# A change to a kernel

A Trainium2 kernel in raw Bass. Each change is traced through the code before it is run; then its result is given, and at the end why.

## The inputs

From the reference program:

~~~python
D_MODEL = 1024
BATCH = 1
SEQ = 128
DEPTH = 2
DEC_BATCH = 1
DEC_SEQ = 512
PAST_LEN = 128
GRID_W = 64
N_SSD = (DEPTH + 1) // 2
N_GDN = DEPTH // 2
CHUNK = 64
CONV_K = 3
EPS = 1e-6
SSD_INNER = 2 * D_MODEL
SSD_HEAD_DIM = 64
SSD_HEADS = SSD_INNER // SSD_HEAD_DIM
SSD_GROUPS = 4
SSD_HPG = SSD_HEADS // SSD_GROUPS
SSD_STATE = 128
SSD_GN = SSD_GROUPS * SSD_STATE
SSD_CONV_DIM = SSD_INNER + 2 * SSD_GN
SSD_PROJ = SSD_INNER + SSD_CONV_DIM + 2 * SSD_HEADS
GDN_HEADS = 8
GDN_DK = 128
GDN_DV = 256
GDN_QK = GDN_HEADS * GDN_DK
GDN_VW = GDN_HEADS * GDN_DV
GDN_CONV_DIM = 2 * GDN_QK + GDN_VW
GDN_PROJ = GDN_CONV_DIM + GDN_VW + 4 * GDN_HEADS
PEER_HEADS = 8
N_KEYS = 128
N_EXPERTS = N_KEYS * N_KEYS
PEER_TOPK = 16
PEER_DKEY = 256
PEER_HALF = PEER_DKEY // 2
PEER_BLOCK = 128
kernel_name = "bidir_ssd_deltanet_peer_diffusion_step"
~~~

The reference program's inputs, by name, type and shape:

~~~text
x_prompt: float32 [1, 128, 1024]
x_sample: float32 [1, 512, 1024]
c: float32 [1, 1024]
state_ssd_fwd: float32 [1, 1, 32, 64, 128]
state_ssd_bwd: float32 [1, 1, 32, 64, 128]
state_gdn_fwd: float32 [1, 1, 8, 128, 256]
state_gdn_bwd: float32 [1, 1, 8, 128, 256]
c_ctx: float32 [1024]
w_mod: float32 [2, 1024, 6144]
b_mod: float32 [2, 6144]
norm_mix_g: float32 [2, 1024]
norm_ffn_g: float32 [2, 1024]
ssd_w_in: float32 [1, 1024, 5184]
ssd_conv_w: float32 [1, 3, 3072]
ssd_conv_b: float32 [1, 3072]
ssd_dt_bias: float32 [1, 2, 32]
ssd_a_log: float32 [1, 2, 32]
ssd_d: float32 [1, 32]
ssd_norm_g: float32 [1, 2048]
ssd_w_out: float32 [1, 2048, 1024]
gdn_w_in: float32 [1, 1024, 6176]
gdn_conv_w: float32 [1, 3, 4096]
gdn_dt_bias: float32 [1, 2, 8]
gdn_a_log: float32 [1, 2, 8]
gdn_norm_g: float32 [1, 256]
gdn_w_out: float32 [1, 2048, 1024]
peer_w_q: float32 [2, 1024, 2048]
peer_keys: float32 [2, 2, 8, 128, 128]
peer_u: float32 [2, 16384, 1024]
peer_v: float32 [2, 16384, 1024]
final_norm_g: float32 [1024]
~~~

## The kernel

This version passes the check below. Parts that the changes do not touch are left out, as marked.

~~~python
from contextlib import ExitStack
import concourse.bass as bass
import numpy as np
from concourse import mybir
ALU = mybir.AluOpType
ACT = mybir.ActivationFunctionType
AX = mybir.AxisListType
F32 = mybir.dt.float32
U32 = mybir.dt.uint32
F16 = mybir.dt.float16
F32R = mybir.dt.float32r
P = 128
# ... lines 13 to 16 left out
NC = T // P
# ... lines 18 to 27 left out
SG, SR, SP_, SN = 4, 8, 64, 128
SH = SG * SR
SXT = SR * SP_ // P
SCONV = SXT + 2
STILES = SCONV + SXT
SINNER = SH * SP_
GH, GDK, GDV = 8, 128, 256
GVT = GDV // P
GCONV = 2 + GVT
GTILES = GCONV + GVT
# ... lines 38 to 61 left out
class Slots:
    def __init__(self, sem, order):
        self.ready = [sem(f"psum{s}_ready") for s in range(NSLOT)]
        self.free = [sem(f"psum{s}_free") for s in range(NSLOT)]
        self.per = [0] * NSLOT
        self.at = {}
        for key, slot in order:
            self.at[key] = (slot, self.per[slot])
            self.per[slot] += 1
    def slot(self, key):
        return self.at[key][0]
# ... lines 73 to 79 left out
    def wait(self, engine, key, i=0):
        s, n = self.at[key]
        engine.wait_ge(self.ready[s], i * self.per[s] + n + 1)
# ... lines 83 to 92 left out
        self.ps = ctx.enter_context(nc.psum_tensor("psum", [P, NSLOT, SLOT], F32))
# ... lines 94 to 110 left out
def one(ap, i):
    return ap[:, bass.ds(i, 1)]
# ... lines 113 to 115 left out
def banked(slot):
    return slot.rearrange("p (b t) -> p b t", b=2)[:, :, 0:BANKED]
def three_passes(nc, slot, w, x, start, stop):
    out = banked(slot)
# ... lines 120 to 124 left out
def halves(ap):
    return ap.rearrange("p (b t) -> p b t", b=2)
# ... lines 127 to 146 left out
def modulation_phase(k):
# ... lines 148 to 150 left out
    with ExitStack() as ctx:
# ... lines 152 to 162 left out
        def _(sp):
# ... lines 164 to 167 left out
            with sp.Fori(0, N // 2) as i:
                for b in range(2):
                    sp.wait_ge(made[b], i + 1)
                    sp.dma_start(w[:, b], d["w_mod"][bass.ds(2 * i + b, 1)].rearrange("o p k n -> p (o k) n")
                                 ).then_inc(w_loaded[b], 16)
        @block.scalar
        def _(act):
            act.wait_ge(small, 32)
            nc.scalar.activation(silu[:], cond[:], ACT.Silu).then_inc(activated, 1)
# ... lines 177 to 193 left out
        def _(dve):
            dve.sem_inc(taken, 2)
            with dve.Fori(0, N // 2) as i:
                for b in range(2):
                    dve.wait_ge(made[b], i + 2)
                    nc.vector.tensor_copy(rows[:, bass.ds((2 * i + b) * 4 * P, 4 * P)], k.ps[0:2, b, 0:4 * P]
# ... lines 200 to 301 left out
def conv_taps(nc, out, slot, w0, w2):
    def add(shift, w):
        for _, lo, hi, at in PIECES:
# ... lines 305 to 307 left out
            last = nc.vector.scalar_tensor_tensor(to, slot[:, at + a - lo:at + b - lo], w, to, ALU.mult, ALU.add)
# ... lines 309 to 312 left out
def out_projection_phase(k, name, w_dram, src, tiles, layer):
    nc = k.nc
    with ExitStack() as ctx:
# ... lines 316 to 325 left out
        def _(sp):
            with sp.Fori(0, KT // 2) as i:
                for b in range(2):
                    sp.wait_ge(w_split, 2 * i + b + 1)
                    sp.dma_start(w[:, b], w_dram[bass.ds(2 * i + b, 1)].rearrange("o p k n -> p (o k) n")
# ... lines 331 to 362 left out
        def _(dve):
# ... lines 364 to 368 left out
            def add(n, b):
                dve.wait_ge(made, n + 3)
                for g, lo, hi, at in PIECES:
                    x = k.x[:, bass.ds(n, 1), lo:hi].rearrange("p o t -> p (o t)")
                    gate = k.mod[:, layer, 2, bass.ds(n, 1), g]
                    last = nc.vector.scalar_tensor_tensor(x, k.ps[:, b, at:at + hi - lo], gate, x, ALU.mult, ALU.add)
                last.then_inc(taken, 1)
            low(0, 0)
            for t in range(tiles):
                dve.wait_ge(src_hi_ready, t + 1)
                nc.vector.tensor_tensor(slo[:, t], src[:, t], shi[:, t].bitcast(F32), ALU.subtract
                                        ).then_inc(src_split, 1)
            low(1, 1)
            with dve.Fori(0, KT // 2 - 1) as i:
                for b in range(2):
                    low(2 * i + 2 + b, b)
                    add(2 * i + b, b)
            for n in range(KT - 2, KT):
                add(n, n % 2)
def mixer_input(k, ctx, layer):
    return [ctx.enter_context(k.nc.sbuf_tensor(f"mixer_in{layer}_{n}", [P, KT, T], F32R)) for n in ("hi", "lo")]
SDT, SDTA, SACS, SW, SDEC = range(5)
def ssd_steps_phase(k, stats):
    nc, d = k.nc, k.dram
    H2 = 2 * SH
    with ExitStack() as ctx:
        sb, sem = k.stage(ctx, "ssd_dt")
        w, bias, alog = sb("w", [P, KT, H2]), sb("bias", [P, H2]), sb("alog", [P, H2])
        e, u, l = (sb(n, [P, NC * H2]) for n in ("e", "u", "l"))
        loaded, made, raw, steps, neg_a = (sem(s) for s in ("loaded", "product_ready", "raw", "softplus", "minus_a"))
        dta_ready, sums, weighed = sem("dta_ready"), sem("sums_ready"), sem("exponents")
        dt = stats[:, SDT].rearrange("p c h -> p (c h)")
        block = ctx.enter_context(nc.Block())
        sum_ps = k.ps[:, 1, 0:NC * H2].rearrange("p (c h) -> p c h", h=H2)
        tot_ps = k.ps[:, 2, 0:NC * H2].rearrange("p (c h) -> p c h", h=H2)
        @block.sync
        def _(sp):
            sp.dma_start(w[:], d["ssd_w_dt"]).then_inc(loaded, 16)
            sp.dma_start(bias[:], d["ssd_dt_bias"]).then_inc(loaded, 16)
            sp.dma_start(alog[:], d["ssd_a_log"]).then_inc(loaded, 16)
        @block.tensor
        def _(pe):
            pe.wait_ge(loaded, 48)
            for c in range(NC):
                for t in range(KT):
                    last = nc.tensor.matmul(k.ps[:, 0, c * H2:(c + 1) * H2], k.h[:, t, c * P:(c + 1) * P], w[:, t],
                                            start=(t == 0), stop=(t == KT - 1))
            last.then_inc(made, 1)
            pe.wait_ge(dta_ready, 1)
            for i, tri in enumerate(("tri_f", "tri_b")):
                for c in range(NC):
                    nc.tensor.matmul(sum_ps[:, c, i * SH:(i + 1) * SH], k.c(tri),
                                     stats[:, SDTA, c, i * SH:(i + 1) * SH], start=True, stop=True)
            nc.tensor.matmul(k.ps[:, 2, 0:NC * H2], k.c("ones"), stats[:, SDTA].rearrange("p c h -> p (c h)"),
                             start=True, stop=True).then_inc(sums, 1)
        @block.scalar
        def _(act):
            act.wait_ge(loaded, 48)
            nc.scalar.activation(alog[:], alog[:], ACT.Exp).then_inc(neg_a, 1)
            act.wait_ge(raw, 1)
            softplus_steps(nc, act, "act", dt, e[:], u[:], l[:], steps)
            act.wait_ge(weighed, 1)
            nc.scalar.activation(stats[:, SW], stats[:, SW], ACT.Exp)
            nc.scalar.activation(stats[:, SDEC], tot_ps, ACT.Exp).then_inc(weighed, 1)
        @block.vector
        def _(dve):
            dve.wait_ge(loaded, 48)
            dve.wait_ge(made, 1)
            nc.vector.tensor_tensor(stats[:, SDT], k.ps[:, 0, 0:NC * H2].rearrange("p (c h) -> p c h", h=H2),
                                    bcast(bias[:], 1, [P, NC, H2]), ALU.add).then_inc(raw, 1)
            softplus_steps(nc, dve, "dve", dt, e[:], u[:], l[:], steps)
            dve.wait_ge(neg_a, 1)
            nc.vector.scalar_tensor_tensor(stats[:, SDTA], stats[:, SDT], -1.0, bcast(alog[:], 1, [P, NC, H2]),
                                           ALU.mult, ALU.mult).then_inc(dta_ready, 1)
            dve.wait_ge(sums, 1)
            nc.vector.tensor_copy(stats[:, SACS], sum_ps)
            dve.drain()
            nc.vector.tensor_tensor(stats[:, SW], tot_ps, stats[:, SACS], ALU.subtract).then_inc(weighed, 1)
            dve.wait_ge(weighed, 2)
            nc.vector.tensor_tensor(stats[:, SW], stats[:, SW], stats[:, SDT], ALU.mult)
def ssd_groups_phase(k, parts, stats, y):
    nc, d = k.nc, k.dram
    NW = 2
# ... lines 452 to 462 stand in the diff
        w = sb("w", [P, KT, P])
        whi, wlo = sb("w_hi", [P, NW, KT, P], F32R), sb("w_lo", [P, NW, KT, P], F32R)
        convw_all, convw = sb("convw_all", [P, SG, SCONV, 4]), sb("convw", [P, SCONV, 4])
        skip_all, skip = sb("skip_all", [P, SG, SXT]), sb("skip", [P, SXT])
        st = sb("stats", [P, 5, NC, 2, SR])
        xbc = sb("xbc", [P, SCONV, T])
        tok = sb("tok", [P, NC, (SXT + 1) * P])
        cb = sb("cb", [P, T])
        state = sb("state", [P, 2, NC - 1, SXT * P])
        lm = sb("lm", [P, 2, 2, T])
        ea = sb("ea", [P, 2, 2, T])
        m = sb("m", [P, 2, T])
        tap = m
        xw = ea[:, 0].rearrange("p d t -> p (d t)")[:, 0:2 * SXT * P].rearrange("p (b n) -> p b n", b=2)
        decayed = ea[:, 1].rearrange("p d t -> p (d t)")[:, 0:SXT * P]
        ctx_state = lm[:, 1].rearrange("p d t -> p (d t)")[:, 0:2 * SXT * P].rearrange("p (b n) -> p b n", b=2)
        ysum = sb("ysum", [P, T])
        B, C = xbc[:, SXT], xbc[:, SXT + 1]
        small, w_loaded, w_split = sem("small_loaded"), sem("w_loaded"), sem("w_split")
        init_loaded, group_free, stat_ready = sem("init_loaded"), sem("group_free"), sem("stat_ready")
        centre, tapped, convolved, gated = sem("centre_ready"), sem("tapped"), sem("convolved"), sem("z_ready")
        turned, cb_ready = sem("turned"), sem("cb_ready")
        weighted, states_ready, ctx_ready, ctx_stored = (sem(s) for s in (
            "weighted", "states_ready", "ctx_ready", "ctx_stored"))
        diff, lm_ready, m_ready, m_used = sem("diff_ready"), sem("lm_ready"), sem("m_ready"), sem("m_used")
        ps = k.ps
        block = ctx.enter_context(nc.Block())
        @block.sync
        def _(sp):
            sp.dma_start(convw_all[:], d["ssd_conv"]).then_inc(small, 16)
            sp.dma_start(skip_all[:], d["ssd_skip"]).then_inc(small, 16)
            with sp.Fori(0, SG) as i:
                for t in range(STILES):
                    if t == SCONV:
                        sp.wait_ge(group_free, i + 1)
                        for dr, first in ((FWD, 0), (BWD, NC - 2)):
                            sp.dma_start(state[:, dr, first], d["ssd_state"][bass.ds(2 * i + dr, 1)]
                                         .rearrange("o n p -> n (o p)")).then_inc(init_loaded, 16)
                    sp.wait_ge(w_split, STILES * i + t + 1)
                    sp.dma_start(w[:], d["ssd_w_in"][bass.ds(STILES * i + t, 1)]
                                 .rearrange("o p k n -> p (o k) n")).then_inc(w_loaded, 16)
                for dr in range(2):
                    sp.wait_ge(ctx_ready, 2 * i + dr + 1)
                    sp.dma_start(d["ssd_out"][bass.ds(2 * i + dr, 1)].rearrange("o n p -> n (o p)"),
                                 ctx_state[:, dr]).then_inc(ctx_stored, 16)
            sp.wait_ge(ctx_stored, 32 * SG)
# ... lines 509 to 515 stand in the diff
                    for kt in range(KT):
# ... lines 517 to 522 stand in the diff
                    s = slots.slot(("turn", c))
                    for t in range(SXT + 1):
                        last = nc.tensor.transpose(ps[:, s, t * P:(t + 1) * P], xbc[:, t, c * P:(c + 1) * P],
                                                   k.c("ident"))
                    last.then_inc(slots.ready[s], 1)
                slots.claim(pe, "cb", i)
                s = slots.slot("cb")
                for c in range(NC):
                    last = nc.tensor.matmul(ps[:, s, c * P:(c + 1) * P], B[:, c * P:(c + 1) * P],
                                            C[:, c * P:(c + 1) * P], start=True, stop=True)
                last.then_inc(slots.ready[s], 1)
                pe.wait_ge(turned, NC * (i + 1))
                for n, (dr, c) in enumerate(incs):
                    pe.wait_ge(weighted, len(incs) * i + n + 1)
                    slots.claim(pe, ("inc", n), i)
                    s = slots.slot(("inc", n))
                    nc.tensor.matmul(ps[:, s, 0:SXT * P], tok[:, c, SXT * P:], xw[:, n % 2],
                                     start=True, stop=True).then_inc(slots.ready[s], 1)
                def sums(r):
                    for dr, what, tri in ((FWD, "sumf", "tri_f"), (BWD, "sumb", "tri_b")):
                        slots.claim(pe, (what, r), i)
                        s = slots.slot((what, r))
                        for c in range(NC):
                            last = nc.tensor.matmul(ps[:, s, c * P:(c + 1) * P],
                                                    st[:, SDTA, c, dr, r:r + 1].to_broadcast([P, P]), k.c(tri),
                                                    start=True, stop=True)
                        last.then_inc(slots.ready[s], 1)
                pe.wait_ge(stat_ready, i + 1)
                sums(0)
                for r in range(SR):
                    if r + 1 < SR:
                        sums(r + 1)
# ... lines 555 to 560 stand in the diff
                        pe.wait_ge(init_loaded, 32 * (i + 1))
                    pe.wait_ge(m_ready, SR * i + r + 1)
                    hp = slice(r * SP_, (r + 1) * SP_)
                    for c in range(NC):
                        cs = slice(c * P, (c + 1) * P)
                        o = ps[half:half + SP_, s, cs]
                        last = nc.tensor.matmul(o, tok[:, c, hp], m[:, r % 2, cs], start=True, stop=(c == CTXC))
                        if c != CTXC:
                            for dr in range(2):
                                last = nc.tensor.matmul(o, state[:, dr, c, hp], ea[:, r % 2, dr, cs],
                                                        start=False, stop=(dr == 1))
                    last.then_inc(m_used, 1)
                    if r % 2:
                        pe.wait_ge(m_used, SR * i + r + 1)
                        pe.sem_inc(slots.ready[s], 1)
        @block.scalar
        def _(act):
            act.wait_ge(small, 32)
            with act.Fori(0, SG) as i:
                act.wait_ge(group_free, i + 1)
                act.wait_ge(stat_ready, i + 1)
                for t in range(SCONV + 1):
                    if t < SCONV:
                        slots.wait(act, ("proj", t), i)
                        if t >= 2:
                            act.wait_ge(convolved, SCONV * i + t - 1)
                        nc.scalar.activation(halves(tap[:, t % 2]), banked(ps[:, slots.slot(("proj", t))]), ACT.Identity,
                                             scale=convw[:, t, 1:2], bias=convw[:, t, 3:4]).then_inc(centre, 1)
# ... lines 589 to 601 stand in the diff
                    nc.scalar.copy(tok[:, c], ps[:, s, 0:(SXT + 1) * P]).then_inc(slots.free[s], 1)
                    act.drain()
                    act.sem_inc(turned, 1)
                for r in range(SR):
                    act.wait_ge(diff, SR * i + r + 1)
                    for dr, what in ((FWD, "sumf"), (BWD, "sumb")):
                        slots.wait(act, (what, r), i)
                        s = slots.slot((what, r))
                        nc.scalar.activation(ea[:, r % 2, dr], ps[:, s, 0:T], ACT.Exp).then_inc(slots.free[s], 1)
# ... lines 611 to 616 stand in the diff
            dve.sem_inc(w_split, 1)
            def split_tile(i, t):
                dve.wait_ge(w_loaded, 16 * (STILES * i + t + 1))
                split_weights(nc, dve, whi[:, t % NW], wlo[:, t % NW], w[:]).then_inc(w_split, 1)
            dve.sem_inc(group_free, 1)
            dve.wait_ge(small, 32)
            with dve.Fori(0, SG) as i:
                dve.wait_ge(group_free, i + 1)
                nc.vector.tensor_copy(st[:].rearrange("p k c d r -> p (k c d) r"),
                                      stats[:].rearrange("p k c (d h) -> p (k c d) h", h=SH)[:, :, bass.ts(i, SR)])
                nc.vector.tensor_copy(skip[:], skip_all[:, bass.ds(i, 1)].rearrange("p o t -> p (o t)"))
                nc.vector.tensor_copy(convw[:], convw_all[:, bass.ds(i, 1)].rearrange("p o t n -> p (o t) n"))
                dve.drain()
                dve.sem_inc(stat_ready, 1)
                for t in range(NW):
                    split_tile(i, t)
                for t in range(SCONV):
                    dve.wait_ge(centre, SCONV * i + t + 1)
                    s = slots.slot(("proj", t))
                    conv_taps(nc, tap[:, t % 2], ps[:, s], convw[:, t, 0:1], convw[:, t, 2:3]
                              ).then_inc(slots.free[s], 1)
                    dve.drain()
# ... lines 639 to 647 stand in the diff
                dve.wait_ge(turned, NC * (i + 1))
                dve.wait_ge(init_loaded, 32 * (i + 1))
                def weigh(n):
                    dr, c = incs[n]
                    nc.vector.tensor_tensor(xw[:, n % 2].rearrange("p (r q) -> p r q", q=SP_),
                                            tok[:, c, 0:SXT * P].rearrange("p (r q) -> p r q", q=SP_),
                                            bcast(st[:, SW, c, dr], 2, [P, SR, SP_]), ALU.mult
                                            ).then_inc(weighted, 1)
                weigh(0)
                for n, (dr, c) in enumerate(incs):
                    if n + 1 < len(incs):
                        if n >= 1:
                            slots.wait(dve, ("inc", n - 1), i)
                        weigh(n + 1)
                    s = slots.slot(("inc", n))
                    if c == CTXC:
                        slots.wait(dve, ("inc", n), i)
                        nc.vector.tensor_copy(ctx_state[:, dr], ps[:, s, 0:SXT * P]).then_inc(slots.free[s], 1)
                        dve.drain()
                        dve.sem_inc(ctx_ready, 1)
                        continue
                    nc.vector.tensor_tensor(decayed.rearrange("p (r q) -> p r q", q=SP_),
                                            state[:, dr, c].rearrange("p (r q) -> p r q", q=SP_),
                                            bcast(st[:, SDEC, c, dr], 2, [P, SR, SP_]), ALU.mult)
                    dve.drain()
                    slots.wait(dve, ("inc", n), i)
                    nc.vector.tensor_tensor(state[:, dr, c + 1 if dr == FWD else c - 1], ps[:, s, 0:SXT * P],
                                            decayed, ALU.add).then_inc(slots.free[s], 1)
                    dve.drain()
                dve.sem_inc(states_ready, 1)
                def differences(r):
                    for dr, what, neg in ((FWD, "sumf", "neg_f"), (BWD, "sumb", "neg_b")):
                        slots.wait(dve, (what, r), i)
                        s = slots.slot((what, r))
                        for c in range(NC):
                            cs = slice(c * P, (c + 1) * P)
                            last = nc.vector.scalar_tensor_tensor(
                                lm[:, r % 2, dr, cs], ps[:, s, cs], st[:, SACS, c, dr, r:r + 1], k.c(neg),
                                ALU.subtract, ALU.add)
                    last.then_inc(diff, 1)
                def heads_out(q):
                    slots.wait(dve, ("y", q), i)
                    s = slots.slot(("y", q))
                    nc.vector.scalar_tensor_tensor(ysum[:], xbc[:, q], skip[:, q:q + 1], ps[:, s, 0:T],
# ... lines 692 to 700 stand in the diff
                        if r >= 1:
                            dve.wait_ge(m_used, SR * i + r)
                        else:
                            dve.wait_ge(ctx_stored, 32 * i + 32)
                        differences(r + 1)
                    if r >= 2 and r % 2 == 0:
                        heads_out(r // 2 - 1)
                    dve.wait_ge(lm_ready, SR * i + r + 1)
                    nc.vector.tensor_tensor(ea[:, r % 2], ea[:, r % 2], bcast(C, 1, [P, 2, T]), ALU.mult)
                    for c in range(NC):
                        cs = slice(c * P, (c + 1) * P)
                        nc.vector.tensor_scalar(lm[:, r % 2, BWD, cs], lm[:, r % 2, BWD, cs],
                                                st[:, SDT, c, BWD, r:r + 1], None, ALU.mult)
                    dve.drain()
                    for c in range(NC):
                        cs = slice(c * P, (c + 1) * P)
                        nc.vector.scalar_tensor_tensor(m[:, r % 2, cs], lm[:, r % 2, FWD, cs],
                                                       st[:, SDT, c, FWD, r:r + 1], lm[:, r % 2, BWD, cs],
                                                       ALU.mult, ALU.add)
                    dve.drain()
                    nc.vector.tensor_tensor(m[:, r % 2], m[:, r % 2], cb[:], ALU.mult)
                    dve.drain()
                    dve.sem_inc(m_ready, 1)
                heads_out(SXT - 1)
                dve.sem_inc(group_free, 1)
def ssd_mixer(k):
    nc = k.nc
    with ExitStack() as ctx:
        y = ctx.enter_context(nc.sbuf_tensor("ssd_y", [P, SINNER // P, T], F32))
        with ExitStack() as inner:
            stats = inner.enter_context(nc.sbuf_tensor("ssd_stats_all", [P, 5, NC, 2 * SH], F32))
            parts = mixer_input(k, inner, 0)
            with ExitStack() as whole:
                k.hidden(whole, "ssd_in")
                adaln_phase(k, 0, 0, parts)
                ssd_steps_phase(k, stats)
            ssd_groups_phase(k, parts, stats, y)
        gain = ctx.enter_context(nc.sbuf_tensor("ssd_gain", [P, SINNER // P], F32))
        with ExitStack() as inner:
            _, sem = k.stage(inner, "ssd_gain")
            got = sem("loaded")
            block = inner.enter_context(nc.Block())
            @block.sync
            def _(sp):
                sp.dma_start(gain[:], k.dram["ssd_norm"]).then_inc(got, 16)
                sp.wait_ge(got, 16)
        def finish(dve, rstd):
            for t in range(SINNER // P):
                nc.vector.scalar_tensor_tensor(y[:, t], y[:, t], gain[:, t:t + 1], rstd[:], ALU.mult, ALU.mult)
        norm_phase(k, "ssd_norm", y, SINNER // P, finish)
        out_projection_phase(k, "ssd_out", k.dram["ssd_w_out"], y, SINNER // P, 0)
GB, GG, GC, GNBE, GKW, GDEC = range(6)
def gdn_steps_phase(k, stats):
    nc, d = k.nc, k.dram
    H2 = 2 * GH
    with ExitStack() as ctx:
        sb, sem = k.stage(ctx, "gdn_g")
        w, bias, alog = sb("w", [P, KT, 2 * H2]), sb("bias", [P, H2]), sb("alog", [P, H2])
        e, u, l = (sb(n, [P, NC * H2]) for n in ("e", "u", "l"))
        loaded, made, raw, steps, neg_a = (sem(s) for s in ("loaded", "product_ready", "raw", "softplus", "minus_a"))
        g_ready, sums, weighed = sem("g_ready"), sem("sums_ready"), sem("exponents")
        g = stats[:, GG].rearrange("p c h -> p (c h)")
        block = ctx.enter_context(nc.Block())
        raw_ps = k.ps[:, 0, 0:NC * 2 * H2].rearrange("p (c w h) -> p c w h", w=2, h=H2)
        sum_ps = k.ps[:, 1, 0:NC * H2].rearrange("p (c h) -> p c h", h=H2)
        tot_ps = k.ps[:, 2, 0:NC * H2].rearrange("p (c h) -> p c h", h=H2)
        @block.sync
        def _(sp):
            sp.dma_start(w[:], d["gdn_w_ab"]).then_inc(loaded, 16)
            sp.dma_start(bias[:], d["gdn_dt_bias"]).then_inc(loaded, 16)
            sp.dma_start(alog[:], d["gdn_a_log"]).then_inc(loaded, 16)
        @block.tensor
        def _(pe):
            pe.wait_ge(loaded, 48)
            for c in range(NC):
                for t in range(KT):
                    last = nc.tensor.matmul(k.ps[:, 0, c * 2 * H2:(c + 1) * 2 * H2], k.h[:, t, c * P:(c + 1) * P],
                                            w[:, t], start=(t == 0), stop=(t == KT - 1))
            last.then_inc(made, 1)
            pe.wait_ge(g_ready, 1)
# ... lines 781 to 814 left out
def gdn_heads_phase(k, parts, stats, y, gain):
    nc, d = k.nc, k.dram
    NW = 2
# ... lines 818 to 821 left out
    order = [(("proj", t), t % 4) for t in range(GTILES)] + [("qsum", 2), ("ksum", 3)]
    order += [(("turn", c), c % 2) for c in range(NC)] + [("kk", 2), ("qk", 3), (("g", 0), 0), (("g", 1), 1)]
    for n in range(LEVELS):
        for dr in range(2):
            if n:
                order += [(("lx", n, dr), 2 * dr)]
            order += [(("xt", n, dr), 2 * dr + 1)]
            if 0 < n < LEVELS - 1:
                order += [(("xi", n, dr), 2 * dr)]
    for dr, c in steps:
        if c != CTXC:
            order += [(("ks", dr, c), 2 * dr)]
        order += [(("vn", dr, c), 2 * dr + 1)]
        if c != last_of[dr]:
            order += [(("kv", dr, c), 2 * dr)]
    order += [(("o", v), v) for v in range(GVT)] + [("osum", 2)]
    with ExitStack() as ctx:
        sb, sem = k.stage(ctx, "gdn")
        slots = Slots(sem, order)
        w = sb("w", [P, KT, P])
        whi, wlo = sb("w_hi", [P, NW, KT, P], F32R), sb("w_lo", [P, NW, KT, P], F32R)
# ... lines 843 to 858 left out
        ctx_state = sb("ctx_state", [P, 2, GDV])
        assert 2 * NC * GDV <= 4 * T and GVT == 2
        vn = products[:].rearrange("p m t -> p (m t)")[:, 0:2 * NC * GDV].rearrange("p (d c n) -> p d c n", d=2, c=NC)
        tap, sq, root = lx, level, xi
        def out_tile(i, v):
            return y[:, bass.ds(GVT * i + v, 1)].rearrange("p o t -> p (o t)")
        small, w_loaded, w_split = sem("small_loaded"), sem("w_loaded"), sem("w_split")
        init_loaded, head_free, stat_ready = sem("init_loaded"), sem("head_free"), sem("stat_ready")
        centre, tapped, convolved, gated = sem("centre_ready"), sem("tapped"), sem("convolved"), sem("z_ready")
# ... lines 868 to 875 left out
        aqk_ready, ctx_stored = sem("aqk_ready"), sem("ctx_stored")
        osq, oroot, o_in_psum_read = sem("o_squared"), sem("o_rooted"), sem("o_read")
        ps = k.ps
# ... lines 879 to 884 left out
        def _(sp):
            sp.dma_start(convw_all[:], d["gdn_conv"]).then_inc(small, 16)
            sp.dma_start(masks[:], d["levels"]).then_inc(small, 16)
            sp.sem_inc(ctx_stored, 32)
            with sp.Fori(0, GH) as i:
                for t in range(GTILES):
                    if t == GCONV:
                        sp.wait_ge(head_free, i + 1)
                        for dr, first in ((FWD, 0), (BWD, NC - 2)):
                            sp.dma_start(state[:, dr, first], d["gdn_state"][bass.ds(2 * i + dr, 1)]
                                         .rearrange("o n p -> n (o p)")).then_inc(init_loaded, 16)
                    sp.wait_ge(w_split, GTILES * i + t + 1)
                    sp.dma_start(w[:], d["gdn_w_in"][bass.ds(GTILES * i + t, 1)]
                                 .rearrange("o p k n -> p (o k) n")).then_inc(w_loaded, 16)
                for dr in range(2):
                    sp.wait_ge(state_ready[dr], (NS - 1) * i + 2)
                    sp.dma_start(d["gdn_out"][bass.ds(2 * i + dr, 1)].rearrange("o n p -> n (o p)"),
                                 ctx_state[:, dr]).then_inc(ctx_stored, 16)
            sp.wait_ge(ctx_stored, 32 * (GH + 1))
        @block.tensor
        def _(pe):
            with pe.Fori(0, GH) as i:
                def use(key):
                    slots.claim(pe, key, i)
                    return slots.slot(key)
                def done(key, last):
                    last.then_inc(slots.ready[slots.slot(key)], 1)
                for t in range(GTILES):
                    pe.wait_ge(w_split, GTILES * i + t + 2)
                    s = use(("proj", t))
                    for kt in range(KT):
                        last = three_passes(nc, ps[:, s], (whi[:, t % NW, kt], wlo[:, t % NW, kt]),
                                            (parts[0][:, kt], parts[1][:, kt]), kt == 0, kt == KT - 1)
                    done(("proj", t), last)
# ... lines 919 to 923 left out
                for c in range(NC):
                    s = use(("turn", c))
                    for t in range(1 + GVT):
                        last = nc.tensor.transpose(ps[:, s, t * P:(t + 1) * P], qkv[:, 1 + t, cs(c)], k.c("ident"))
                    done(("turn", c), last)
# ... lines 929 to 1009 left out
        def _(act):
            act.wait_ge(small, 32)
            with act.Fori(0, GH) as i:
                act.wait_ge(head_free, i + 1)
                act.wait_ge(stat_ready, i + 1)
                for t in range(GCONV + 1):
                    if t < GCONV:
                        slots.wait(act, ("proj", t), i)
                        if t >= 2:
                            act.wait_ge(convolved, GCONV * i + t - 1)
                        nc.scalar.activation(halves(tap[:, t % 2]), banked(ps[:, slots.slot(("proj", t))]), ACT.Copy,
                                             scale=convw[:, t, 1:2]).then_inc(centre, 1)
                    if t >= 1:
                        act.wait_ge(tapped, GCONV * i + t)
                        nc.scalar.activation(qkv[:, t - 1], tap[:, (t - 1) % 2], ACT.Silu).then_inc(convolved, 1)
                for t in range(GVT):
                    slots.wait(act, ("proj", GCONV + t), i)
                    s = slots.slot(("proj", GCONV + t))
                    nc.scalar.activation(halves(out_tile(i, t)), banked(ps[:, s]), ACT.Silu).then_inc(slots.free[s], 1)
                act.drain()
                act.sem_inc(gated, 1)
                for n in range(2):
                    nc.scalar.activation(sq[:, n], qkv[:, n], ACT.Square).then_inc(squared, 1)
                for n, key in enumerate(("qsum", "ksum")):
                    slots.wait(act, key, i)
                    s = slots.slot(key)
# ... lines 1036 to 1039 left out
                for c in range(NC):
                    slots.wait(act, ("turn", c), i)
                    s = slots.slot(("turn", c))
# ... lines 1043 to 1045 left out
                for dr in range(2):
                    act.wait_ge(diff, 2 * i + dr + 1)
                    s = slots.slot(("g", dr))
# ... lines 1049 to 1053 left out
                for n in range(1, LEVELS):
                    for dr in range(2):
                        slots.wait(act, ("lx", n, dr), i)
                        s = slots.slot(("lx", n, dr))
# ... lines 1058 to 1060 left out
                for v in range(GVT):
                    slots.wait(act, ("o", v), i)
                    nc.scalar.activation(sq[:, v], ps[:, slots.slot(("o", v)), 0:T], ACT.Square).then_inc(osq, 1)
                slots.wait(act, "osum", i)
                s = slots.slot("osum")
# ... lines 1066 to 1070 left out
        def _(dve):
            slots.credit(dve)
            dve.sem_inc(w_split, 1)
            def split_tile(i, t):
                dve.wait_ge(w_loaded, 16 * (GTILES * i + t + 1))
                split_weights(nc, dve, whi[:, t % NW], wlo[:, t % NW], w[:]).then_inc(w_split, 1)
# ... lines 1077 to 1080 left out
            with dve.Fori(0, GH) as i:
                def result(key):
                    slots.wait(dve, key, i)
                    return ps[:, slots.slot(key)], slots.free[slots.slot(key)]
                dve.wait_ge(head_free, i + 1)
                nc.vector.tensor_copy(st[:].rearrange("p k c (d o) -> p (k c d) o", o=1),
                                      stats[:].rearrange("p k c (d h) -> p (k c d) h", h=GH)[:, :, bass.ds(i, 1)])
                nc.vector.tensor_copy(convw[:], convw_all[:, bass.ds(i, 1)].rearrange("p o t n -> p (o t) n"))
                dve.drain()
                dve.sem_inc(stat_ready, 1)
                for t in range(NW):
                    split_tile(i, t)
                for t in range(GCONV):
                    dve.wait_ge(centre, GCONV * i + t + 1)
                    s = slots.slot(("proj", t))
# ... lines 1096 to 1099 left out
                    if t + NW < GTILES:
                        split_tile(i, t + NW)
                for t in range(GCONV, GTILES - NW):
                    slots.wait(dve, ("proj", t), i)
                    split_tile(i, t + NW)
# ... lines 1105 to 1165 left out
                dve.wait_ge(ctx_stored, 32 * i + 32)
                for m in range(NS):
# ... lines 1168 to 1184 left out
                    for dr, c in pair:
# ... lines 1186 to 1188 left out
                        if c == CTXC:
                            nc.vector.tensor_copy(ctx_state[:, dr], src[:, 0:GDV]).then_inc(free, 1)
# ... lines 1191 to 1197 left out
                dve.wait_ge(gated, i + 1)
# ... lines 1199 to 1247 left out
def peer_retrieval_phase(k, layer, parts, picks):
    nc, d = k.nc, k.dram
    order = [(("proj", s), s) for s in range(2)] + [(("score", s), 2 + s) for s in range(2)]
    K2 = TOPK * TOPK
    with ExitStack() as ctx:
        sb, sem = k.stage(ctx, f"top{layer}")
        slots = Slots(sem, order)
# ... lines 1255 to 1270 left out
        ps = k.ps
        block = ctx.enter_context(nc.Block())
        @block.sync
        def _(sp):
            with sp.Fori(0, PH) as i:
                for s in range(2):
                    sp.wait_ge(w_free, 2 * i + s + 1)
                    sp.dma_start(w[:, s], d[f"peer_w_q{layer}"][bass.ds(2 * i + s, 1)]
                                 .rearrange("o p k n -> p (o k) n")).then_inc(w_loaded[s], 16)
                    sp.dma_start(keys[:, s], d[f"peer_keys{layer}"][bass.ds(2 * i + s, 1)]
                                 .rearrange("o p n -> p (o n)")).then_inc(k_loaded[s], 16)
        @block.tensor
        def _(pe):
            pe.sem_inc(w_free, 2)
            with pe.Fori(0, PH) as i:
                for s in range(2):
                    pe.wait_ge(w_split[s], i + 1)
                    slots.claim(pe, ("proj", s), i)
# ... lines 1289 to 1292 left out
                for s in range(2):
# ... lines 1294 to 1300 left out
                    slots.wait(pe, ("score", s), i)
                    pe.sem_inc(w_free, 1)
        @block.scalar
        def _(act):
# ... lines 1305 to 1309 left out
            def scores(i):
# ... lines 1311 to 1316 left out
                for s in range(2):
                    slots.wait(act, ("proj", s), i)
                    nc.scalar.copy(halves(q[:, s]), banked(ps[:, s])).then_inc(slots.free[s], 1)
                    act.drain()
                    act.sem_inc(q_ready, 1)
                for s in range(2):
                    slots.wait(act, ("score", s), i)
# ... lines 1324 to 1347 left out
        def _(dve):
            dve.sem_inc(score_free, 2)
            with dve.Fori(0, PH) as i:
# ... lines 1351 to 1385 left out
                for n in range(3):
                    nc.vector.tensor_copy(picks[:, :, n, bass.ts(i, TOPK)], out[:, n])
                dve.drain()
def peer_gates_phase(k, layer, picks, gates):
# ... lines 1390 to 1392 left out
    with ExitStack() as ctx:
# ... lines 1394 to 1405 left out
        ps = k.ps
# ... lines 1407 to 1409 left out
        def _(sp):
            for b in range(2):
                sp.sem_inc(stored[b], 16)
            with sp.Fori(0, NC) as c:
                for b in range(2):
                    sp.wait_ge(staged[b], 4 * PER * (c + 1))
                    sp.dma_start(gates[bass.ds(2 * c + b, 1)].rearrange("o p k t -> p (o k) t"), stage[:, b]
# ... lines 1417 to 1443 left out
        def _(act):
            for j in range(2):
                act.sem_inc(ps_free[j], 2)
            with act.Fori(0, NC) as c:
                for b in range(2):
                    act.wait_ge(stored[b], 16 * (c + 1))
                    with act.Fori(0, PER) as g:
                        n = (2 * c + b) * PER + g
                        for j in range(2):
                            for q in range(2):
                                act.wait_ge(used[j], 2 * n + q + 3)
                                to = stage[:, b].rearrange("p k t -> p t k")
                                nc.scalar.activation(to[:, bass.ds(2 * G * g + G * j + TG * q, TG)],
# ... lines 1457 to 1461 left out
        def _(dve):
# ... lines 1463 to 1478 left out
            with dve.Fori(0, NC) as c:
                for b in range(2):
                    with dve.Fori(0, PER) as g:
                        n = (2 * c + b) * PER + g
                        for j in range(2):
                            now = pick[:, :, bass.ds(2 * G * n + G * j, G)]
# ... lines 1485 to 1493 left out
def peer_experts_phase(k, layer, parts, gates):
# ... lines 1495 to 1497 left out
    assert EB == 2
    with ExitStack() as ctx:
# ... lines 1500 to 1510 left out
        activated, gated = sem("activated"), sem("gated")
        ps = k.ps
# ... lines 1513 to 1515 left out
        def _(sp):
            with sp.Fori(0, NB // 2) as i:
                for b in range(2):
                    n = 2 * i + b
                    sp.wait_ge(u_split, n + 1)
                    sp.dma_start(u[:, b], u_dram[bass.ds(n, 1)].rearrange("o p e k n -> p (o e k n)")
                                 ).then_inc(u_loaded[b], 16)
                    sp.wait_ge(gated, EB * (n + 1))
                    sp.dma_start(g[:, b].rearrange("p n e t -> p n (e t)"),
                                 g_dram[bass.ds(n, 1)].rearrange("o p n e t -> p (o n) (e t)")
                                 ).then_inc(g_loaded[b], 16)
                    sp.wait_ge(v_split, n + 1)
                    sp.dma_start(v[:, b], v_dram[bass.ds(n, 1)].rearrange("o p e n -> p (o e n)")
# ... lines 1529 to 1563 left out
        def _(act):
# ... lines 1565 to 1574 left out
            def activate(n, b):
                for e in range(EB):
                    act.wait_ge(s_ready[e], n + 3)
                    act.wait_ge(a_split, EB * n + e + 1)
                    nc.scalar.activation(halves(act_out[:, e]), banked(ps[:, e]), ACT.Gelu).then_inc(s_free[e], 1)
                    act.drain()
                    act.sem_inc(activated, 1)
                    act.wait_ge(gated, EB * (n + 2) + e + 1)
# ... lines 1583 to 1597 left out
        def _(dve):
            dve.sem_inc(gated, 2 * EB)
# ... lines 1600 to 1610 left out
            def gate(n, b, i, e):
# ... lines 1612 to 1615 left out
                nc.vector.tensor_tensor(ae, ae, g[:, b, :, e], ALU.mult).then_inc(gated, 1)
# ... lines 1617 to 1690 left out
def lay_out(a):
# ... lines 1692 to 1702 left out
    xw = SXT * P
# ... lines 1704 to 1713 left out
    out["ssd_conv"] = conv.reshape(4, SG, SCONV, P).transpose(3, 1, 2, 0)
    out["ssd_skip"] = np.repeat(a["ssd_d"][0], SP_).reshape(SG, SXT, P).transpose(2, 0, 1)
# ... lines 1716 to 1746 left out
def kernel(**inputs):
# ... lines 1748 to 1753 left out
    outputs = {"y": (P, KT, T), "ssd_out": (2 * SG, SN, SXT * P), "gdn_out": (2 * GH, GDK, GDV)}
# ... lines 1755 to 1764 left out
~~~

## The check

Each version is built for the chip and then run in the instruction-level simulator with its race detector on. The run must end, and the outputs must be finite and agree with the reference within bounds. A version can fail by a data race, a semaphore race, a deadlock, NaN or inf, wrong values, a read of memory that it has not written, or a refusal by the build. The simulator fills memory that was never written with NaN and refuses most reads of bytes that still belong to an earlier tile.

## Change 1, to the kernel above

~~~diff
--- before.py
+++ after.py
@@ -452,11 +452,11 @@
     assert STILES % NW == 0
     FWD, BWD = 0, 1
     incs = [(FWD, 0), (BWD, 3), (FWD, 1), (BWD, 2), (FWD, 2), (BWD, 1), (FWD, CTXC), (BWD, CTXC)]
-    order = [(("proj", t), t % 4) for t in range(STILES)]
-    order += [(("turn", c), (STILES + c) % 4) for c in range(NC)]
+    order = [(("proj", t), t % 4) for t in range(SCONV)]
+    order += [(("turn", c), (SCONV + c) % 4) for c in range(NC)]
     order += [("cb", 3)] + [(("inc", n), 2 + n % 2) for n in range(len(incs))]
     order += [((what, r), slot) for r in range(SR) for what, slot in (("sumf", 0), ("sumb", 1))]
-    order += [(("y", q), 2 + q % 2) for q in range(SXT)]
+    order += [((what, n + q), 2 + q % 2) for q in range(SXT) for what, n in (("proj", SCONV), ("y", 0))]
     with ExitStack() as ctx:
         sb, sem = k.stage(ctx, "ssd")
         slots = Slots(sem, order)
@@ -509,7 +509,7 @@
         @block.tensor
         def _(pe):
             with pe.Fori(0, SG) as i:
-                for t in range(STILES):
+                def project(t):
                     pe.wait_ge(w_split, STILES * i + t + 2)
                     slots.claim(pe, ("proj", t), i)
                     s = slots.slot(("proj", t))
@@ -517,6 +517,8 @@
                         last = three_passes(nc, ps[:, s], (whi[:, t % NW, kt], wlo[:, t % NW, kt]),
                                             (parts[0][:, kt], parts[1][:, kt]), kt == 0, kt == KT - 1)
                     last.then_inc(slots.ready[s], 1)
+                for t in range(SCONV):
+                    project(t)
                 pe.wait_ge(convolved, SCONV * (i + 1))
                 for c in range(NC):
                     slots.claim(pe, ("turn", c), i)
@@ -555,6 +557,7 @@
                     q, half = r // 2, (r % 2) * SP_
                     s = slots.slot(("y", q))
                     if r % 2 == 0:
+                        project(SCONV + q)
                         slots.claim(pe, ("y", q), i)
                     if r == 0:
                         pe.wait_ge(states_ready, i + 1)
@@ -589,13 +592,6 @@
                     if t >= 1:
                         act.wait_ge(tapped, SCONV * i + t)
                         nc.scalar.activation(xbc[:, t - 1], tap[:, (t - 1) % 2], ACT.Silu).then_inc(convolved, 1)
-                for t in range(SXT):
-                    slots.wait(act, ("proj", SCONV + t), i)
-                    s = slots.slot(("proj", SCONV + t))
-                    nc.scalar.activation(halves(y[:, bass.ds(SXT * i + t, 1)].rearrange("p o t -> p (o t)")),
-                                         banked(ps[:, s]), ACT.Silu).then_inc(slots.free[s], 1)
-                act.drain()
-                act.sem_inc(gated, 1)
                 for c in range(NC):
                     slots.wait(act, ("turn", c), i)
                     s = slots.slot(("turn", c))
@@ -611,6 +607,14 @@
                     nc.scalar.activation(lm[:, r % 2], lm[:, r % 2], ACT.Exp)
                     act.drain()
                     act.sem_inc(lm_ready, 1)
+                    if r % 2 == 0:
+                        q = r // 2
+                        slots.wait(act, ("proj", SCONV + q), i)
+                        s = slots.slot(("proj", SCONV + q))
+                        nc.scalar.activation(halves(y[:, bass.ds(SXT * i + q, 1)].rearrange("p o t -> p (o t)")),
+                                             banked(ps[:, s]), ACT.Silu).then_inc(slots.free[s], 1)
+                        act.drain()
+                        act.sem_inc(gated, 1)
         @block.vector
         def _(dve):
             slots.credit(dve)
@@ -639,9 +643,6 @@
                     dve.sem_inc(tapped, 1)
                     if t + NW < STILES:
                         split_tile(i, t + NW)
-                for t in range(SCONV, STILES - NW):
-                    slots.wait(dve, ("proj", t), i)
-                    split_tile(i, t + NW)
                 slots.wait(dve, "cb", i)
                 s = slots.slot("cb")
                 nc.vector.tensor_copy(cb[:], ps[:, s, 0:T]).then_inc(slots.free[s], 1)
@@ -692,9 +693,11 @@
                                                    ALU.mult, ALU.add).then_inc(slots.free[s], 1)
                     dve.drain()
                     out = y[:, bass.ds(SXT * i + q, 1)].rearrange("p o t -> p (o t)")
+                    dve.wait_ge(gated, SXT * i + q + 1)
                     nc.vector.tensor_tensor(out, ysum[:], out, ALU.mult)
+                    if q + NW < SXT:
+                        split_tile(i, SCONV + q + NW)
                     dve.drain()
-                dve.wait_ge(gated, i + 1)
                 differences(0)
                 for r in range(SR):
                     if r + 1 < SR:
~~~

### Trace

**Step 1. Hunks in order.**
- `order`: `proj` 0 to 5 stay at `t % 4`, `turn` slots come from `SCONV + c`, and `proj` 6 to 9 are interleaved with `y` 0 to 3 in slots 2 and 3.
- PE: the projection body becomes `project(t)`, called for t = 0..5 up front.
- PE: `project(SCONV + q)` runs at even r, before the claim of `("y", q)`.
- ACT: the four SiLU evacuations into `y`, with one `gated` increment, leave the prologue.
- ACT: one evacuation with a drain and a `gated` increment appears at each even r, after `lm_ready`.
- DVE: the loop that split tiles 7+ with `slots.wait(dve, ("proj", t), i)` is removed.
- DVE: `heads_out(q)` waits `gated` at `SXT * i + q + 1` and splits tile `SCONV + q + NW` when `q + NW < SXT`. The single `gated` wait before `differences(0)` goes.

**Step 2. Constants.** SR = 8, SP_ = 64, so SXT = 8*64/128 = 4, SCONV = 6, STILES = 10. SG = 4 and NW = 2. `incs` has chunk indices 0 to 3 plus CTXC.

**Step 3. Slot order against PE issue order.** Slot 2 in program order: proj2, turn0, turn4, inc0, inc2, inc4, inc6, proj6, y0, proj8, y2. Slot 3: proj3, turn1, cb, inc1, inc3, inc5, inc7, proj7, y1, proj9, y3. PE issues `project(6)` then the claim of y0 at r = 0, `project(7)` and y1 at r = 2, and so on. The sequences agree. One free per use: proj 0..5 by `conv_taps(...).then_inc(slots.free[s], 1)`, proj 6..9 by the moved ACT instruction, y by `heads_out`. The bodies of `claim` and `credit` are left out, so only the order is checked. Consistent.

**Step 4. Does the y claim wait on something that PE itself holds back?** At r = 0 PE runs `sums(0)`, `sums(1)`, `project(6)`, then claims y0, which needs ACT's SiLU of proj 6. ACT reaches that after `diff` at 1, both exponentials and `lm_ready`. `diff` 1 comes from DVE's `differences(0)`, which needs only `sums(0)`. No cycle among PE and ACT here.

**Step 5. Which tiles are split, and when?** DVE: `for t in range(NW): split_tile(i, t)` gives tiles 0 and 1. In the convolution loop, `if t + NW < STILES` holds for t = 0..5, giving tiles 2 to 7. Then `heads_out(0)` splits tile 6 + 0 + 2 = 8, and `heads_out(1)` tile 9. Heads 2 and 3 split nothing. Ten splits per group, matching `STILES`. Tile 8 overwrites `whi[:, 0]`, last read by `project(6)`; the `gated` wait above it implies that ACT saw proj 6 ready, so PE had finished. The weight reuse is ordered.

**Step 6. The semaphore `w_split`, group i = 0.** `dve.sem_inc(w_split, 1)` makes it 1. After tile t is split it is t + 2. After the convolution loop, tile 7 is split and `w_split` is 9. PE's `project(6)` waits 8 and `project(7)` waits 9: both are satisfied. `project(8)` waits 10 at r = 4, and `heads_out(0)` runs on DVE at r = 2. That by itself is early enough.

**Step 7. SP's use of the same semaphore.** SP runs `sp.wait_ge(w_split, STILES * i + t + 1)` before each load. Tile 8 waits 9: met, and the load is issued. Tile 9 waits 10, so tile 8 must be split first, since there is a single buffer `w`. That split has moved from the prologue into `heads_out(0)`. SP now stops at t = 9 until DVE gets to r = 2. Does anything that DVE needs before r = 2 come later on SP's stream?

**Step 8. What stands behind tile 9 on SP.** After the t loop come `sp.wait_ge(ctx_ready, 2 * i + dr + 1)` and the store of `ctx_state[:, dr]` with `.then_inc(ctx_stored, 16)`. Both stores of group 0 are behind the blocked wait. No earlier store exists for i = 0.

**Step 9. DVE before r = 2.** `differences(0)` runs. At r = 0, `r + 1 < SR` is true and `r >= 1` false, so the other arm executes: `dve.wait_ge(ctx_stored, 32 * i + 32)`, which for i = 0 is 32. It precedes `differences(1)`, because `ctx_state` lies in `lm[:, 1]`. Could a starting credit supply the 32? The whole sync body is printed: it has no `sem_inc(ctx_stored, ...)`, and ends with `sp.wait_ge(ctx_stored, 32 * SG)` = 128, exactly 4 groups * 2 stores * 16. The DVE prologue shows increments to `w_split` and `group_free`, plus `slots.credit(dve)`, which handles the slot semaphores. The DeltaNet phase does have `sp.sem_inc(ctx_stored, 32)` with a final `GH + 1`; this phase has neither.

**Step 10. The cycle.** SP waits for `w_split` 10. Only the split of tile 8 makes it 10, in `heads_out(0)`, at DVE's r = 2. DVE at r = 0 waits for `ctx_stored` 32, raised only by the two stores behind SP's wait. Each engine executes its own stream in program order, and neither wait can be met by another engine: ACT and PE never touch either semaphore. The value is 0 against 32 and 9 against 10, on every schedule.

**Step 11. The former arrangement as a check.** The removed loop ran t = 6, 7 and split tiles 8 and 9 before `incs`, so SP passed t = 9 and reached the stores while DVE was still ahead of r = 0. The removed block therefore carried the progress that SP needed.

**Step 12. Remaining places.** In `heads_out`, `out` is read after `gated` at 4i + q + 1; ACT drains before each increment, so increments count 4 per group and the value matches. `ysum` has a drain before its read. ACT's write of the next group's `y` touches other tiles. The SiLU operands are the same PSUM source and SBUF destination as before, legal for ScalarE. No new buffers, so no space question. PE would have gone on to wait `m_ready` 1, which DVE does not raise at r = 0 until past the blocked wait. ACT, after its r = 0 SiLU, waits `diff` 2, likewise blocked.

**Step 13. Weighing.** No race or stale read is found before the first group's head loop. The certain fault is the SP and DVE cycle of step 10, in group 0, independent of timing. The expected outcome is a stop with SP on `w_split`, DVE on `ctx_stored`, ACT on `diff` and PE on `m_ready`.

Verdict before the run: it deadlocks (chance of passing: 3 in 100).

### Result

The version deadlocked.

~~~text
DeadlockException: Deadlock detected!
simulate(): machine quiescent with 40 timeline(s) still parked — deadlock:
  Core 0: DVE waits for SP, SP waits for DVE.
  The program has branches, so an instruction said to be still to come may never run.
  Core 0: DVE is stuck at I-2058 (EventSemaphore, just before kernel.py:685): ssd_ctx_
~~~

## Trying a fix

Step 10 found this cycle: the message's DVE stop at line 685, its text cut after `ssd_ctx_`, is the `ctx_stored` wait for 32, against SP's `w_split` wait for 10. The repair must issue both context stores before SP waits to load tile 9.

~~~diff
--- before.py
+++ after.py
@@ -499,11 +499,12 @@
                             sp.dma_start(state[:, dr, first], d["ssd_state"][bass.ds(2 * i + dr, 1)]
                                          .rearrange("o n p -> n (o p)")).then_inc(init_loaded, 16)
+                    if t == SCONV + NW + 1:
+                        for dr in range(2):
+                            sp.wait_ge(ctx_ready, 2 * i + dr + 1)
+                            sp.dma_start(d["ssd_out"][bass.ds(2 * i + dr, 1)].rearrange("o n p -> n (o p)"),
+                                         ctx_state[:, dr]).then_inc(ctx_stored, 16)
                     sp.wait_ge(w_split, STILES * i + t + 1)
                     sp.dma_start(w[:], d["ssd_w_in"][bass.ds(STILES * i + t, 1)]
                                  .rearrange("o p k n -> p (o k) n")).then_inc(w_loaded, 16)
-                for dr in range(2):
-                    sp.wait_ge(ctx_ready, 2 * i + dr + 1)
-                    sp.dma_start(d["ssd_out"][bass.ds(2 * i + dr, 1)].rearrange("o n p -> n (o p)"),
-                                 ctx_state[:, dr]).then_inc(ctx_stored, 16)
             sp.wait_ge(ctx_stored, 32 * SG)
         @block.tensor
~~~

The stores now follow tile 8's load. DVE raises `ctx_ready` before the head loop, with tiles 0 to 7 split, so both stores can issue and `ctx_stored` reaches 32. `heads_out(0)` then splits tile 8 and releases tile 9, which `heads_out(1)` splits before `project(9)` needs it. Each group still makes ten loads of `w` and two stores. The remaining risk is a race hidden behind the first stop, in the moved projections or `gated`; their printed waits appear sufficient. Chance of passing: 88 in 100.

The patched version passed the check.

The run confirms that both stores can issue before tile 9's wait and that no second fault shows in the simulator; the patched version was not run on a chip. The patch cures the cycle and gives up no overlap, since tile 8's split already follows DVE's wait for the stores. "The repair must issue both context stores" is too strong: DVE could wait for `("proj", 6)` and split tile 8 before that wait.

## Why change 1 failed

The rule comes from the code: each stream runs in order, so a wait also holds back everything after it on that engine, here the stores that DVE needs first. In the kernel before the change, the loop `for t in range(SCONV, STILES - NW)` split tiles 8 and 9 before the head loop, which let SP reach its stores. By the code's counts a chip would hang too; not run there.

The trace in hindsight. The trace's verdict was right, and steps 7 to 10 decided it. One clause of step 10 is false: "ACT and PE never touch either semaphore". PE waits on `w_split` in `project`, through `pe.wait_ge(w_split, STILES * i + t + 2)`. The true fact is that neither raises either semaphore, which leaves the cycle intact. Step 1 is also wrong that the removed loop split "tiles 7+": it ran t = 6 and 7 and split tiles 8 and 9, as step 11 says. Step 12's "same PSUM source" fails for `proj` 8 and 9, which moved from slots 0 and 1 to slots 2 and 3; reading them there stays legal. Step 3 left `claim` and `credit` unchecked, as their bodies are left out; the patched version passed with that slot order. The message confirms that DVE and SP wait for each other and where DVE stands; that SP's wait is the one on `w_split` follows from the code, as the printed part does not name it. Step 13's places for ACT and PE remain likely, since the message names neither engine.

To carry over. When a buffer-freeing step is moved later on one engine, list what stands behind the other engine's wait for it, and check that nothing there is needed before the moved step.
